# Feed-forward gate and up products: a fourth seven-product pair, two weight pairs split by DMA cast and accumulate, new slot counts and block groups

A Trainium2 kernel in Tile, reviewed for correctness before it was run.

## The reference

~~~python
import jax, jax.numpy as jnp
from jax import lax
import numpy as np
D_MODEL = 2048
BATCH = 1
SEQ = 256
DEPTH = 1
GLA_HEADS = 4
GLA_DK = D_MODEL // 16
GLA_DV = D_MODEL // 8
GLA_GATE_RANK = 16
GLA_GATE_TAU = 16.0
GLA_CHUNK = 64
CONV_WIDTH = 4
NSA_HEADS = 8
NSA_KV_HEADS = 2
NSA_GROUP = NSA_HEADS // NSA_KV_HEADS
NSA_HEAD_DIM = 128
CMP_BLOCK = 32
CMP_STRIDE = 16
CMP_HIDDEN = 128
SEL_BLOCK = 64
SEL_TOPK = 16
WINDOW = 512
Q_BLOCK = 128
D_FF = -(-8 * D_MODEL // (3 * 256)) * 256
EPS = 1e-6
NEG = -1e30
GLA_QK = GLA_HEADS * GLA_DK
GLA_VW = GLA_HEADS * GLA_DV
GLA_QKV = 2 * GLA_QK + GLA_VW
NSA_QW = NSA_HEADS * NSA_HEAD_DIM
NSA_KVW = NSA_KV_HEADS * NSA_HEAD_DIM
MIX_WIDTH = GLA_VW + NSA_QW
PROJ_SIZES = (GLA_QKV, GLA_GATE_RANK, GLA_VW, NSA_QW, NSA_KVW, NSA_KVW, NSA_KVW, NSA_KVW, NSA_KVW, NSA_KVW, 3 * NSA_HEADS)
PROJ_WIDTH = sum(PROJ_SIZES)
kernel_name = 'hybrid_gla_nsa_block'
def rms_norm(u, g):
    uf = u.astype(jnp.float32)
    y = uf * lax.rsqrt(jnp.mean(uf * uf, axis=-1, keepdims=True) + EPS)
    return (y * g.astype(jnp.float32)).astype(u.dtype)
def causal_short_conv(u, w):
    s = u.shape[1]
    up = jnp.pad(u, ((0, 0), (CONV_WIDTH - 1, 0), (0, 0)))
    return sum(up[:, i:i + s] * w[i] for i in range(CONV_WIDTH))
def gla_mixer(q, k, v, gate_lr, out_gate, gate_w2, gate_b, norm_g):
    b_, s, _ = q.shape
    h, c = GLA_HEADS, GLA_CHUNK
    n_chunks = s // c
    log_a = jax.nn.log_sigmoid((gate_lr @ gate_w2 + gate_b).astype(jnp.float32)) / GLA_GATE_TAU
    def chunks(u, d):
        return u.reshape(b_, n_chunks, c, h, d).transpose(1, 0, 3, 2, 4)
    qc = chunks(q.astype(jnp.float32) * GLA_DK ** -0.5, GLA_DK)
    kc = chunks(k.astype(jnp.float32), GLA_DK)
    vc = chunks(v.astype(jnp.float32), GLA_DV)
    gc = chunks(log_a, GLA_DK)
    causal = jnp.tril(jnp.ones((c, c), dtype=bool))[:, :, None]
    def step(state, inp):
        qi, ki, vi, gi = inp
        b = jnp.cumsum(gi, axis=2)
        o_inter = jnp.einsum('bhtd,bhde->bhte', qi * jnp.exp(b), state)
        decay = jnp.exp(jnp.where(causal, b[:, :, :, None, :] - b[:, :, None, :, :], -jnp.inf))
        scores = jnp.einsum('bhtd,bhsd,bhtsd->bhts', qi, ki, decay)
        o_intra = jnp.einsum('bhts,bhse->bhte', scores, vi)
        b_last = b[:, :, -1:, :]
        state = (jnp.exp(b_last[:, :, 0, :])[..., None] * state
                 + jnp.einsum('bhsd,bhse->bhde', ki * jnp.exp(b_last - b), vi))
        return state, o_inter + o_intra
    state0 = jnp.zeros((b_, h, GLA_DK, GLA_DV), jnp.float32)
    _, o = lax.scan(step, state0, (qc, kc, vc, gc))
    o = o.transpose(1, 0, 3, 2, 4).reshape(b_, s, h, GLA_DV)
    o = rms_norm(o, norm_g) * jax.nn.silu(out_gate.astype(jnp.float32)).reshape(b_, s, h, GLA_DV)
    return o.reshape(b_, s, GLA_VW).astype(q.dtype)
def nsa_mixer(q, kc_raw, vc_raw, ks_raw, vs_raw, kw_raw, vw_raw, gate_logits,
              q_g, kc_g, ks_g, kw_g, k_pos, k_w1, k_w2, v_pos, v_w1, v_w2):
    b_, s, _ = q.shape
    hk, g, dh = NSA_KV_HEADS, NSA_GROUP, NSA_HEAD_DIM
    n_cmp = (s - CMP_BLOCK) // CMP_STRIDE + 1
    n_sel_blocks = s // SEL_BLOCK
    n_sel = min(SEL_TOPK, n_sel_blocks)
    scale = dh ** -0.5
    def heads(u, n):
        return u.reshape(b_, s, n, dh).transpose(0, 2, 1, 3)
    qh = rms_norm(heads(q, NSA_HEADS), q_g).reshape(b_, hk, g, s, dh)
    cmp_idx = jnp.arange(n_cmp)[:, None] * CMP_STRIDE + jnp.arange(CMP_BLOCK)[None, :]
    def compress(u, pos, w1, w2):
        blocks = u[:, :, cmp_idx] + pos
        flat = blocks.reshape(b_, hk, n_cmp, CMP_BLOCK * dh)
        return jax.nn.silu(flat @ w1) @ w2
    k_cmp = rms_norm(compress(heads(kc_raw, hk), k_pos, k_w1, k_w2), kc_g)
    v_cmp = compress(heads(vc_raw, hk), v_pos, v_w1, v_w2)
    cmp_end = jnp.arange(n_cmp) * CMP_STRIDE + CMP_BLOCK - 1
    c_start = jnp.arange(n_cmp)[:, None] * CMP_STRIDE
    s_start = jnp.arange(n_sel_blocks)[None, :] * SEL_BLOCK
    overlap = jnp.clip(jnp.minimum(c_start + CMP_BLOCK, s_start + SEL_BLOCK)
                       - jnp.maximum(c_start, s_start), 0, None).astype(jnp.float32) / CMP_STRIDE
    k_sel = rms_norm(heads(ks_raw, hk), ks_g).reshape(b_, hk, n_sel_blocks, SEL_BLOCK, dh)
    v_sel = heads(vs_raw, hk).reshape(b_, hk, n_sel_blocks, SEL_BLOCK, dh)
    win_pad = ((0, 0), (0, 0), (WINDOW, 0), (0, 0))
    k_win = jnp.pad(rms_norm(heads(kw_raw, hk), kw_g), win_pad)
    v_win = jnp.pad(heads(vw_raw, hk), win_pad)
    gates = jax.nn.sigmoid(gate_logits.astype(jnp.float32)).reshape(b_, s, hk, g, 3).transpose(0, 2, 3, 1, 4)
    gather_blocks = jax.vmap(jax.vmap(lambda blk, ix: blk[ix]))
    sel_offsets = jnp.arange(SEL_BLOCK)
    win_offsets = jnp.arange(WINDOW + Q_BLOCK)
    sel_ids = jnp.arange(n_sel_blocks)
    def query_block(s0):
        t = s0 + jnp.arange(Q_BLOCK)
        qb = lax.dynamic_slice_in_dim(qh, s0, Q_BLOCK, axis=3)
        sc = jnp.einsum('bhgqd,bhnd->bhgqn', qb, k_cmp).astype(jnp.float32) * scale
        mc = cmp_end[None, :] <= t[:, None]
        pc = jax.nn.softmax(jnp.where(mc, sc, NEG), axis=-1) * mc
        o_cmp = jnp.einsum('bhgqn,bhnd->bhgqd', pc.astype(v_cmp.dtype), v_cmp)
        imp = jnp.einsum('bhgqn,nj->bhqj', pc, overlap)
        jt = (t // SEL_BLOCK)[:, None]
        forced = (sel_ids == 0) | (sel_ids == jt) | (sel_ids == jt - 1)
        imp = jnp.where(sel_ids > jt, -jnp.inf, jnp.where(forced, jnp.inf, imp))
        _, idx = lax.top_k(imp, n_sel)
        ks = gather_blocks(k_sel, idx).reshape(b_, hk, Q_BLOCK, n_sel * SEL_BLOCK, dh)
        vs = gather_blocks(v_sel, idx).reshape(b_, hk, Q_BLOCK, n_sel * SEL_BLOCK, dh)
        kpos = (idx[..., None] * SEL_BLOCK + sel_offsets).reshape(b_, hk, Q_BLOCK, n_sel * SEL_BLOCK)
        ms = (kpos <= t[:, None])[:, :, None]
        ss = jnp.einsum('bhgqd,bhqkd->bhgqk', qb, ks).astype(jnp.float32) * scale
        ps = jax.nn.softmax(jnp.where(ms, ss, NEG), axis=-1)
        o_sel = jnp.einsum('bhgqk,bhqkd->bhgqd', ps.astype(vs.dtype), vs)
        kwb = lax.dynamic_slice_in_dim(k_win, s0, WINDOW + Q_BLOCK, axis=2)
        vwb = lax.dynamic_slice_in_dim(v_win, s0, WINDOW + Q_BLOCK, axis=2)
        wpos = s0 - WINDOW + win_offsets
        dist = t[:, None] - wpos[None, :]
        mw = (wpos[None, :] >= 0) & (dist >= 0) & (dist < WINDOW)
        sw = jnp.einsum('bhgqd,bhkd->bhgqk', qb, kwb).astype(jnp.float32) * scale
        pw = jax.nn.softmax(jnp.where(mw, sw, NEG), axis=-1)
        o_win = jnp.einsum('bhgqk,bhkd->bhgqd', pw.astype(vwb.dtype), vwb)
        gb = lax.dynamic_slice_in_dim(gates, s0, Q_BLOCK, axis=3)
        return gb[..., 0:1] * o_cmp + gb[..., 1:2] * o_sel + gb[..., 2:3] * o_win
    n_blocks = s // Q_BLOCK
    out = lax.map(query_block, jnp.arange(n_blocks) * Q_BLOCK)
    out = out.transpose(1, 0, 4, 2, 3, 5).reshape(b_, s, NSA_QW)
    return out.astype(q.dtype)
def hybrid_layer(x, attn_norm_g, w_in, gla_conv_w, gla_gate_w2, gla_gate_b, gla_norm_g,
                 nsa_q_norm_g, nsa_kc_norm_g, nsa_ks_norm_g, nsa_kw_norm_g,
                 cmp_k_pos, cmp_k_w1, cmp_k_w2, cmp_v_pos, cmp_v_w1, cmp_v_w2,
                 w_out, ffn_norm_g, w_gate, w_up, w_down):
    n = rms_norm(x, attn_norm_g)
    proj = n @ w_in
    offsets = np.cumsum(PROJ_SIZES)[:-1].tolist()
    (g_qkv, g_lr, g_out, nq, kc, vc, ks, vs, kw, vw, ng) = jnp.split(proj, offsets, axis=-1)
    g_qkv = jax.nn.silu(causal_short_conv(g_qkv, gla_conv_w))
    gq, gk, gv = jnp.split(g_qkv, [GLA_QK, 2 * GLA_QK], axis=-1)
    gla_out = gla_mixer(gq, gk, gv, g_lr, g_out, gla_gate_w2, gla_gate_b, gla_norm_g)
    nsa_out = nsa_mixer(nq, kc, vc, ks, vs, kw, vw, ng,
                        nsa_q_norm_g, nsa_kc_norm_g, nsa_ks_norm_g, nsa_kw_norm_g,
                        cmp_k_pos, cmp_k_w1, cmp_k_w2, cmp_v_pos, cmp_v_w1, cmp_v_w2)
    h = x + jnp.concatenate([gla_out, nsa_out], axis=-1) @ w_out
    m = rms_norm(h, ffn_norm_g)
    return h + (jax.nn.silu(m @ w_gate) * (m @ w_up)) @ w_down
def setup_inputs(seed: int = 0) -> dict:
    key = jax.random.key(seed)
    ks = jax.random.split(key, 22)
    def dense(k, shape, fan_in):
        return jax.random.normal(k, shape, jnp.float32) * fan_in ** -0.5
    def gain(k, d):
        return 1.0 + 0.02 * jax.random.normal(k, (DEPTH, d), jnp.float32)
    dh = NSA_HEAD_DIM
    return {
        'x': jax.random.normal(ks[0], (BATCH, SEQ, D_MODEL), jnp.float32),
        'attn_norm_g': gain(ks[1], D_MODEL),
        'w_in': dense(ks[2], (DEPTH, D_MODEL, PROJ_WIDTH), D_MODEL),
        'gla_conv_w': dense(ks[3], (DEPTH, CONV_WIDTH, GLA_QKV), CONV_WIDTH),
        'gla_gate_w2': dense(ks[4], (DEPTH, GLA_GATE_RANK, GLA_QK), GLA_GATE_RANK),
        'gla_gate_b': 0.02 * jax.random.normal(ks[5], (DEPTH, GLA_QK), jnp.float32),
        'gla_norm_g': gain(ks[6], GLA_DV),
        'nsa_q_norm_g': gain(ks[7], dh),
        'nsa_kc_norm_g': gain(ks[8], dh),
        'nsa_ks_norm_g': gain(ks[9], dh),
        'nsa_kw_norm_g': gain(ks[10], dh),
        'cmp_k_pos': 0.1 * jax.random.normal(ks[11], (DEPTH, CMP_BLOCK, dh), jnp.float32),
        'cmp_k_w1': dense(ks[12], (DEPTH, CMP_BLOCK * dh, CMP_HIDDEN), CMP_BLOCK * dh),
        'cmp_k_w2': dense(ks[13], (DEPTH, CMP_HIDDEN, dh), CMP_HIDDEN),
        'cmp_v_pos': 0.1 * jax.random.normal(ks[14], (DEPTH, CMP_BLOCK, dh), jnp.float32),
        'cmp_v_w1': dense(ks[15], (DEPTH, CMP_BLOCK * dh, CMP_HIDDEN), CMP_BLOCK * dh),
        'cmp_v_w2': dense(ks[16], (DEPTH, CMP_HIDDEN, dh), CMP_HIDDEN),
        'w_out': dense(ks[17], (DEPTH, MIX_WIDTH, D_MODEL), MIX_WIDTH),
        'ffn_norm_g': gain(ks[18], D_MODEL),
        'w_gate': dense(ks[19], (DEPTH, D_MODEL, D_FF), D_MODEL),
        'w_up': dense(ks[20], (DEPTH, D_MODEL, D_FF), D_MODEL),
        'w_down': dense(ks[21], (DEPTH, D_FF, D_MODEL), D_FF),
    }
def reference(x, attn_norm_g, w_in, gla_conv_w, gla_gate_w2, gla_gate_b, gla_norm_g,
              nsa_q_norm_g, nsa_kc_norm_g, nsa_ks_norm_g, nsa_kw_norm_g,
              cmp_k_pos, cmp_k_w1, cmp_k_w2, cmp_v_pos, cmp_v_w1, cmp_v_w2,
              w_out, ffn_norm_g, w_gate, w_up, w_down):
    for l in range(DEPTH):
        x = hybrid_layer(x, attn_norm_g[l], w_in[l], gla_conv_w[l], gla_gate_w2[l], gla_gate_b[l],
                         gla_norm_g[l], nsa_q_norm_g[l], nsa_kc_norm_g[l], nsa_ks_norm_g[l],
                         nsa_kw_norm_g[l], cmp_k_pos[l], cmp_k_w1[l], cmp_k_w2[l], cmp_v_pos[l],
                         cmp_v_w1[l], cmp_v_w2[l], w_out[l], ffn_norm_g[l], w_gate[l], w_up[l],
                         w_down[l])
    return x
_drawn_inputs = setup_inputs
def setup_inputs(seed=0):
    import zlib
    import numpy as np
    out = dict(_drawn_inputs(seed))
    spreads = {}
    factors = {'attn_norm_g': 4.508,
     'gla_gate_w2': 4.034,
     'gla_gate_b': 187.674,
     'gla_norm_g': 6.426,
     'nsa_q_norm_g': 8.0,
     'nsa_kc_norm_g': 200.0,
     'nsa_ks_norm_g': 8.0,
     'nsa_kw_norm_g': 8.0,
     'cmp_k_pos': 8.0,
     'ffn_norm_g': 13.061,
     'cmp_v_pos': 8.0}
    for name, (base, spread) in spreads.items():
        noise = np.random.default_rng([zlib.crc32(name.encode()), seed]).standard_normal(out[name].shape)
        drawn = base * np.exp(spread * noise) if base else spread * noise
        out[name] = __import__('jax').numpy.asarray(drawn.astype(out[name].dtype))
    for name, factor in factors.items():
        out[name] = (out[name] * factor).astype(out[name].dtype)
    return out
~~~

## The kernel before

This version passed the check below.

Parts that the change does not touch are left out, as marked.

~~~python
from contextlib import ExitStack, nullcontext
import concourse.bass as bass
import concourse.tile as tile
from concourse import mybir
from concourse._compat import with_exitstack
from concourse.masks import make_identity
F32 = mybir.dt.float32
F32R = mybir.dt.float32r
BF16 = mybir.dt.bfloat16
AF = mybir.ActivationFunctionType
ALU = mybir.AluOpType
AX = mybir.AxisListType
P = 128
S = 256
NT = S // P
D = 2048
KT = D // P
DFF = 5632
FB = 512
NFB = DFF // FB
EPS = 1e-6
NEG = -1e30
ISQ = 128.0 ** -0.5
NCMP = 15
TAU = 16.0
WARM = (3, 2, 1)
LINE = 256
LEVELS = (0, 1, 2, 4, 8, 16, 32, 64)
NLEV = len(LEVELS)
C_LR, C_GO, C_NQ, C_KC, C_KS, C_KW, C_NG = 2048, 2064, 3088, 4112, 4624, 5136, 5648
# ... lines 31 to 35 left out
):
    nc = tc.nc
    act, mm = nc.scalar.activation, nc.tensor.matmul
    TT, TS, STT = nc.vector.tensor_tensor, nc.vector.tensor_scalar, nc.vector.scalar_tensor_tensor
    kp = ctx.enter_context(tc.tile_pool(name="kp", bufs=1))
    gp = ctx.enter_context(tc.tile_pool(name="gp", bufs=1))
    pp = ctx.enter_context(tc.tile_pool(name="pp", bufs=8, space=bass.MemoryType.PSUM))
    cp = tc.alloc_tile_pool(name="cp", bufs=1)
    s1p = tc.alloc_tile_pool(name="s1p", bufs=1)
    s2p = tc.alloc_tile_pool(name="s2p", bufs=1)
    wp = tc.alloc_tile_pool(name="wp", bufs=2)
    n_tiles = [0]
    def slot(pool, tag, bufs, align=None):
        def f(shape, dt=F32):
            n_tiles[0] += 1
            return pool.tile([P] + list(shape), dt, tag=tag, bufs=bufs, name=f"{tag}_{n_tiles[0]}", align_bytes=align)
        return f
    g4, g2, g1, small = slot(gp, "g4", 24, LINE), slot(s2p, "g2", 13), slot(s1p, "g1", 7), slot(s1p, "sm", 12)
    def bank():
        n_tiles[0] += 1
        return pp.tile([P, 512], F32, tag="bank", name=f"bank_{n_tiles[0]}")
# ... lines 57 to 82 left out
    def weight(tag, nk, w, bufs, dt=F32R):
        n_tiles[0] += 1
        if tag == "raw":
            t = wp.tile([P, 4 * 536], dt, tag=tag, bufs=bufs, name=f"{tag}_{n_tiles[0]}")
            return t[:, :nk * w].rearrange("p (k w) -> p k w", w=w)
        line = LINE // 4
        t = wp.tile([P, 2, 9 * line], dt, tag=tag, bufs=bufs, name=f"{tag}_{n_tiles[0]}", align_bytes=LINE)
        return t[:, :nk, :w]
    def load(src, nk, w):
        r = weight("raw", nk, w, 3, F32)
        last["dma"] = nc.sync.dma_start(r, src)
        return r
    def split(r, nk, w, k0=0, fine=False):
        res = []
        for k in range(k0, nk, 2):
# ... lines 98 to 102 left out
        return res
    def fetch(mat, k0, nk, c0, w):
        return load(mat[k0 * P:(k0 + nk) * P, c0:c0 + w].rearrange("(k p) w -> p k w", p=P), nk, w)
    xv = x.rearrange("(t p) d -> p t d", p=P)
    NQ = 4
# ... lines 108 to 126 left out
    w2b = cp.tile([17, 512], F32, name="w2b")
    gng = cp.tile([P, 256], F32, name="gng")
    cw2 = cp.tile([P, 2, P], F32, name="cw2")
# ... lines 130 to 146 left out
    ident = kp.tile([P, P], F32, name="ident")
    make_identity(nc, ident)
    mhalf = kp.tile([P, 16], F32, name="mhalf")
# ... lines 150 to 154 left out
    cols = kp.tile([P, 164], F32, name="cols")
# ... lines 156 to 161 left out
    kgain = cp.tile([P, 3], F32, name="kgain")
    def cols_rest():
# ... lines 164 to 174 left out
        TS(kgain, gains[:, 1:4], gains[:, 0:1], None, ALU.mult)
    def flip(src, q, gcol, hi, lo):
        for pair in range(2):
            p = bank()
# ... lines 179 to 183 left out
            for part in range(2):
                for j in range(2):
# ... lines 186 to 189 left out
                    else:
                        STT(lo[:, k, :], v, g, f32(hi[:, k, :]), ALU.mult, ALU.subtract)
    def squares(src, q, ss):
        for t in range(NT):
            junk = g2([512])
            act(junk, src[:, t, :], AF.Square, accum_out=ss[:, t, q:q + 1])
    def rms(out, ss):
# ... lines 197 to 199 left out
        rsqrt_(out, ms)
    def chunk(banks, xh, xl, ws, first_, end, parts=((0, 512),), t_first=False):
        order = [(k, t) for k in range(4) for t in range(NT)]
        if t_first:
# ... lines 204 to 212 left out
    n_h, n_l = [], []
    def proj(c0, evac, parts=((0, 512),), start=None):
        w = parts[-1][0] + parts[-1][1]
        banks = [[bank()[:, :pw] for _ in range(NT)] for _, pw in parts]
# ... lines 217 to 228 left out
    ssx = cp.tile([P, NT, NQ], F32, name="ssx")
    rx = cp.tile([P, NT], F32, name="rx")
    rx2 = cp.tile([P, NT], F32, name="rx2")
# ... lines 232 to 258 left out
    lrT = cp.tile([17, S], F32, name="lrT")
# ... lines 260 to 277 left out
    lmask = cp.tile([P, NLEV, P], F32, name="lmask")
    cneg = cp.tile([P, 2, P], BF16, name="cneg")
    identb = cp.tile([P, P], BF16, name="identb")
    mneg = cp.tile([P, NT, NCMP], F32, name="mneg")
    mone = cp.tile([P, NT, NCMP], F32, name="mone")
# ... lines 283 to 285 left out
    def constants():
        nc.gpsimd.memset(lmask, ISQ)
        for li, l in enumerate(LEVELS):
# ... lines 289 to 293 left out
            v = lmask[:, li, :].rearrange("p (b h i) -> p b h i", h=2, i=l)
            nc.gpsimd.memset(v[:, :, 0, :], 0.0)
            affine(v[:, :, 1, :], [[-2 * l, nb], [0, l]], 0, 1)
            affine(v[:, :, 1, :], [[2 * l, nb], [0, l]], l - 1, -1)
        cnegf = g1([2, P])
        nc.gpsimd.memset(cnegf, 0.0)
        affine(cnegf, [[0, 2], [-1, P]], 0, 1, NEG)
        nc.vector.tensor_copy(cneg, cnegf)
        nc.vector.tensor_copy(identb, ident)
        nc.gpsimd.memset(mneg, 0.0)
        affine(mneg, [[P, NT], [-16, NCMP]], -31, 1, NEG)
        nc.gpsimd.memset(mone, 1.0)
        affine(mone, [[P, NT], [-16, NCMP]], -31, 1, 0.0)
    dec = {}
    def gla_gate(lr):
        dec["f"], dec["r"] = g4([4, S]), g4([4, S])
        nc.gpsimd.memset(dec["r"], 0.0)
        for _ in range(20):
            yield
# ... lines 313 to 319 left out
        for i in range(2):
            pz.append(bank())
            for h in range(2):
                c = (2 * i + h) * P
# ... lines 324 to 327 left out
        yield
        act(z, z, AF.Exp, scale=-1.0)
        for _ in range(4):
            yield
# ... lines 332 to 335 left out
        yield
    qT, kT = g4([4, S]), g4([4, S])
    v_sb = [g4([1024]) for _ in range(NT)]
    def turn_pair(src, pair):
        p = bank()
        for j in range(2):
            for t in range(NT):
                c = (2 * pair + j) * P
                transpose(p[:, j * S + t * P:j * S + (t + 1) * P], src[:, t, c:c + P])
            yield
        return p.rearrange("p (j s) -> p j s", j=2)
    def scaled(banks):
        u = g4([NT, 512])
        for t in range(NT):
            act(u[:, t, :], banks[0][t], AF.Copy, scale=rx[:, t:t + 1])
        return u
    def conv(u, ct, dst):
        for _ in range(8):
            yield
        for pair in range(2):
            ps = yield from turn_pair(u, pair)
            y = g2([2, S])
            for c in range(2):
                ch = ct + 2 * pair + c
                TS(y[:, c, :], ps[:, c, :], cw[:, 3, ch:ch + 1], None, ALU.mult)
                for i in range(1, 4):
                    STT(y[:, c, i:], ps[:, c, :S - i], cw[:, 3 - i, ch:ch + 1], y[:, c, i:], ALU.mult, ALU.add)
            yield from dst(pair, y)
    def ev_conv(ct, dst):
        def f(banks):
            urgent.append(conv(scaled(banks), ct, dst))
        return f
    def to_qk(dst):
        def f(pair, y):
            act(dst[:, 2 * pair:2 * pair + 2, :], y, AF.Silu)
            yield
        return f
    def to_v(b):
        def f(pair, y):
            act(y, y, AF.Silu)
            c0 = (4 * b + 2 * pair) * P
            for _ in range(10):
                yield
# ... lines 379 to 383 left out
            for t in range(NT):
                nc.scalar.copy(v_sb[t][:, c0:c0 + 2 * P], p[:, t * S:(t + 1) * S])
        return f
    m_h, m_l = {}, {}
    def gla_decay(hp):
        e = dec[hp] = {}
        hs = slice(2 * hp, 2 * hp + 2)
        def cut(a, l):
            return a.rearrange("p h (n r i) -> p (h n) r i", r=2, i=l)
        f_, r_, q_, k_ = (a[:, hs, :] for a in (dec["f"], dec["r"], qT, kT))
        for l in LEVELS[1:]:
            e[l] = g2([2, S])
            f, r, q, k, ev = (cut(a, l) for a in (f_, r_, q_, k_, e[l]))
            n = f.shape[1]
            act(ev[:, :, 1, :], f[:, :, 1, :], AF.Exp, scale=1.0 / TAU)
            if l > 1:
                act(ev[:, :, 0, :], r[:, :, 0, :], AF.Exp, scale=1.0 / TAU)
            yield
            yield
            TT(r[:, :, 0, :], r[:, :, 0, :], f[:, :, 1, l - 1:l].to_broadcast([P, n, l]), ALU.add)
            TT(f[:, :, 1, :], f[:, :, 1, :], f[:, :, 0, l - 1:l].to_broadcast([P, n, l]), ALU.add)
            if l > 1:
                TT(ev[:, :, 0, :], ev[:, :, 0, :], k[:, :, 0, :], ALU.mult)
            else:
                nc.vector.tensor_copy(ev[:, :, 0, :], k[:, :, 0, :])
            TT(ev[:, :, 1, :], ev[:, :, 1, :], q[:, :, 1, :], ALU.mult)
            yield
            yield
        off = e["off"] = g2([2, S])
        for b, (a, m) in enumerate(((r_, k_), (f_, q_))):
            tb = slice(b * P, (b + 1) * P)
            act(off[:, :, tb], a[:, :, tb], AF.Exp, scale=1.0 / TAU)
            TT(off[:, :, tb], off[:, :, tb], m[:, :, tb], ALU.mult)
        yield
    def gla_scores(h, b, res):
        tb = slice(b * P, (b + 1) * P)
        m, e = g4([NLEV, P]), dec[h // 2]
        for half in range(2):
            p = bank()
            for j in range(4):
                l = LEVELS[4 * half + j]
                u, w = (e[l][:, h % 2, tb],) * 2 if l else (kT[:, h, tb], qT[:, h, tb])
                mm(p[:, j * P:(j + 1) * P], u, w, start=True, stop=True)
                yield
            TT(m[:, 4 * half:4 * half + 4, :], p.rearrange("p (l t) -> p l t", l=4),
               lmask[:, 4 * half:4 * half + 4, :], ALU.mult)
        sc = g1([P])
        nc.vector.tensor_reduce(sc, m.rearrange("p l t -> p t l"), AX.X, ALU.add)
        res["s"] = sc
    def gla_out(h, r0, r1):
# ... lines 434 to 437 left out
        sof = g1([P])
        act(sof, pof[:, 0:P], AF.Copy, scale=ISQ)
        ve = slice(h * 256, (h + 1) * 256)
        po = bank()
        mm(po[:, 0:256], r0["s"], v_sb[0][:, ve], start=True, stop=True)
# ... lines 443 to 446 left out
        yield
        ss = small([NT])
        for t in range(NT):
            junk = g1([256])
            act(junk, po[:, t * 256:(t + 1) * 256], AF.Square, accum_out=ss[:, t:t + 1])
        ro = small([NT])
        TS(ro, ss, 1.0 / 256, EPS, ALU.mult, ALU.add)
        rsqrt_(ro, ro)
        y = g2([NT, 256])
        gv = slice((h % 2) * 256, (h % 2 + 1) * 256)
        for t in range(NT):
            STT(y[:, t, :], po[:, t * 256:(t + 1) * 256], ro[:, t:t + 1], gng, ALU.mult, ALU.mult)
            TT(y[:, t, :], y[:, t, :], gout[h // 2][:, t, gv], ALU.mult)
        urgent.append(gla_turn(h, y))
    def gla_turn(h, y):
        for _ in range(20):
            yield
        if h % 2 == 0:
            m_h[h // 2], m_l[h // 2] = g4([4, S], F32R), g4([4, S], F32R)
        p = bank()
        for j in range(2):
            for t in range(NT):
                transpose(p[:, j * S + t * P:j * S + (t + 1) * P], y[:, t, j * P:(j + 1) * P])
            yield
        put_mix(h // 2, slice(2 * (h % 2), 2 * (h % 2) + 2), slice(0, S), p.rearrange("p (j s) -> p j s", j=2))
    def in_parts(hi, lo, ps):
        act(hi, ps, AF.Copy)
        TT(lo, ps, f32(hi), ALU.subtract)
    def put_mix(i, js, ts, ps):
        in_parts(m_h[i][:, js, ts], m_l[i][:, js, ts], ps)
    def gla_mix():
        units = [(h, b) for h in range(4) for b in range(NT)]
# ... lines 479 to 481 left out
        for i, (h, b) in enumerate(units):
# ... lines 483 to 486 left out
            for _ in gla_scores(h, b, res[h, b]):
                yield
                next(nxt, None)
            if b == 0 and h > 0:
                yield from gla_out(h - 1, res[h - 1, 0], res[h - 1, 1])
        for _ in range(7):
# ... lines 493 to 495 left out
    def ev_kc(banks):
        urgent.append(turn_kc(scaled(banks)))
    def turn_kc(u):
        for _ in range(8):
            yield
        st["uT"] = g4([2, 2, S])
        for pair in range(2):
            ps = yield from turn_pair(u, pair)
            nc.scalar.copy(st["uT"][:, pair], ps)
        later.insert(1 if later else 0, compress())
    def ev_kv(br):
        def f(banks):
            if br == 0:
                for name, shape in (("kh", [2, 2, S]), ("kl", [2, 2, S]), ("vh", [2, NT, S]), ("vl", [2, NT, S])):
                    st[name] = g4(shape, F32R)
            if br == 1:
                gate = st["gate"] = cp.tile([P, NT, 24], F32, name="gate")
            for t in range(NT):
                pv = banks[1][t][:, :S]
                vh = st["vh"][:, br, t, :]
                act(vh, pv, AF.Copy, scale=rx[:, t:t + 1])
                STT(st["vl"][:, br, t, :], pv, rx[:, t:t + 1], f32(vh), ALU.mult, ALU.subtract)
                key_norm(br, t, banks[0][t])
                if br == 1:
                    gt = small([24])
                    TS(gt, banks[1][t][:, S:], rx[:, t:t + 1], -1.0, ALU.mult, ALU.mult)
                    TS(gt, gt, 80.0, None, ALU.min)
                    act(gt, gt, AF.Exp)
                    TS(gt, gt, 1.0, None, ALU.add)
                    nc.vector.reciprocal(gate[:, t, :], gt)
        return f
    def key_norm(br, t, ps):
        ss = small([2])
        for h in range(2):
            junk = g1([P])
            act(junk, ps[:, h * P:(h + 1) * P], AF.Square, accum_out=ss[:, h:h + 1])
        rk = small([2])
        TS(rk, ss, rx2[:, t:t + 1], 1.0 / 128, ALU.mult, ALU.mult)
        TS(rk, rk, EPS, None, ALU.add)
        rsqrt_(rk, rk)
        TS(rk, rk, rx[:, t:t + 1], None, ALU.mult)
        kk = g1([2, P])
        for h in range(2):
            TS(kk[:, h, :], ps[:, h * P:(h + 1) * P], rk[:, h:h + 1], None, ALU.mult)
        urgent.append(key_turn(br, t, kk))
    def key_turn(br, t, kk):
        for _ in range(12):
# ... lines 543 to 548 left out
        kh, kl = (st[name][:, br, :, t * P:(t + 1) * P] for name in ("kh", "kl"))
        act(kh, pv, AF.Copy, scale=g)
        STT(kl, pv, g, f32(kh), ALU.mult, ALU.subtract)
    kcm = cp.tile([P, 2 * NCMP], F32, name="kcm")
    vcm = [cp.tile([NCMP, 2, P], F32R, name=f"vcm{i}") for i in range(2)]
    N2 = 2 * NCMP
    def compress():
        uT = st["uT"]
        for w, w1 in enumerate((k_w1, v_w1)):
            ph = bank()
            nc.vector.memset(ph[:, :P], 0.0)
            for half in range(2):
                j0 = 16 * half
                r = load(w1[0, half * 2048:(half + 1) * 2048, :].rearrange("(j p) h -> p j h", p=P), 16, P)
                blk = g2([16, 2, NCMP])
                for h in range(2):
                    u = uT[:, w, h, j0:j0 + 240].rearrange("p (n j) -> p j n", j=16)
                    TT(blk[:, :, h, :], u, pos[:, w, j0:j0 + 16].unsqueeze(2).to_broadcast([P, 16, NCMP]), ALU.add)
                for _ in range(9):
                    yield
                for j in range(16):
                    g = 32 * (j % 4)
                    mm(ph[g:g + N2, :P], blk[:, j].rearrange("p h n -> p (h n)"), r[:, j, :], start=(half == 0 and j < 4),
                       stop=(half == 1 and j >= 12), tile_position=(0, g), skip_group_check=True)
                    if j % 16 == 15:
                        yield
# ... lines 575 to 580 left out
            hid = g1([32])
            nc.vector.tensor_reduce(hid, pt[:, :P].rearrange("p (g m) -> p m g", g=4), AX.X, ALU.add)
            act(hid, hid, AF.Silu)
            for _ in range(5):
                yield
            pk = bank()
            if w == 0:
                mm(pk[:N2, :P], hid[:, :N2], cw2[:, 0, :], start=True, stop=True)
                ss = small([1])
                junk = g1([P])
                act(junk[:N2], pk[:N2, :P], AF.Square, accum_out=ss[:N2])
                TS(ss[:N2], ss[:N2], 1.0 / 128, EPS, ALU.mult, ALU.add)
                rk = small([1])
                rsqrt_(rk[:N2], ss[:N2])
                kk = g1([P])
# ... lines 596 to 600 left out
                TS(kcm, pt[:, :N2], kgain[:, 0:1], None, ALU.mult)
            else:
                for h in range(2):
                    mm(pk[:NCMP, h * P:(h + 1) * P], hid[:, h * NCMP:(h + 1) * NCMP], cw2[:, 1, :], start=True, stop=True)
                in_parts(vcm[0], vcm[1], pk[:NCMP, :S].rearrange("p (h d) -> p h d", h=2))
            yield
    nq, sc = {}, {}
    def ev_nq(kv):
        def f(banks):
            ss = small([NT, 4])
            q = g4([NT, 512])
            for t in range(NT):
                for j in range(4):
# ... lines 614 to 616 left out
            s_ = sc[kv] = cp.tile([P, NT, 4], F32, name=f"sc{kv}")
            for t in range(NT):
                TS(s_[:, t, :], ss[:, t, :], rx2[:, t:t + 1], 1.0 / 128, ALU.mult, ALU.mult)
            TS(s_, s_, EPS, None, ALU.add)
            rsqrt_(s_.rearrange("p t h -> p (t h)"), s_.rearrange("p t h -> p (t h)"))
            for t in range(NT):
                TS(s_[:, t, :], s_[:, t, :], rx[:, t:t + 1], ISQ, ALU.mult, ALU.mult)
            urgent.append(turn_q(kv, q))
        return f
    def turn_q(kv, q):
        for _ in range(11):
            yield
        qf, qh, ql = g4([4, S]), g4([4, S], F32R), g4([4, S], F32R)
        for pair in range(2):
            js = slice(2 * pair, 2 * pair + 2)
            ps = yield from turn_pair(q, pair)
            in_parts(qh[:, js], ql[:, js], ps)
            nc.scalar.copy(qf[:, js], ps)
        nq[kv] = qf, qh, ql
    def nsa_scores(kv, t, res):
        ns, tb = (t + 1) * P, slice(t * P, (t + 1) * P)
        scv = sc[kv][:, t, :]
        qf, qh, ql = (a[:, :, tb] for a in nq[kv])
        kh, kl = (st[name][:, :, kv, :ns] for name in ("kh", "kl"))
        gv = st["gate"][:, t, 12 * kv:12 * kv + 12].rearrange("p (h b) -> p b h", b=3)
        pr = [g4([2, 2, ns]) for _ in range(2)] if t else [g4([4, 2, ns])]
        pr = [pr[j // 2][:, j % 2] if t else pr[0][:, j] for j in range(4)]
        mxs, nb, sums = small([4, 2]), small([4, 2]), small([4, 2])
        pc_ = bank()
        for j in range(4):
# ... lines 647 to 654 left out
            yield
            nc.vector.tensor_reduce(mxs[:, j, :], sv, AX.X, ALU.max)
            TS(nb[:, j, :], mxs[:, j, :], scv[:, j:j + 1], -1.0, ALU.mult, ALU.mult)
            for b in range(2):
                act(pr[j][:, b, :], sv[:, b, :], AF.Exp, bias=nb[:, j, b:b + 1], scale=scv[:, j:j + 1],
                    accum_out=sums[:, j, b:b + 1])
        c = small([4, NCMP])
        TT(c, pc_[:, :4 * NCMP].rearrange("p (h n) -> p h n", h=4), scv.unsqueeze(2).to_broadcast([P, 4, NCMP]), ALU.mult)
        TT(c, c, mneg[:, t, :].unsqueeze(1).to_broadcast([P, 4, NCMP]), ALU.add)
        mx = small([4])
        nc.vector.tensor_reduce(mx, c, AX.X, ALU.max)
        TT(c, c, mx.unsqueeze(2).to_broadcast([P, 4, NCMP]), ALU.subtract)
        act(c, c, AF.Exp)
        sm = small([4])
        nc.vector.tensor_reduce(sm, c, AX.X, ALU.add)
        nc.vector.reciprocal(sm, sm)
        TT(sm, sm, gv[:, 0, :], ALU.mult)
        TT(c, c, mone[:, t, :].unsqueeze(1).to_broadcast([P, 4, NCMP]), ALU.mult)
        TT(c, c, sm.unsqueeze(2).to_broadcast([P, 4, NCMP]), ALU.mult)
        rs = small([4, 2])
        nc.vector.reciprocal(rs, sums)
        TT(rs, rs, gv[:, 1:3, :].rearrange("p b h -> p h b"), ALU.mult)
# ... lines 677 to 680 left out
    def nsa_out(kv, t, res):
        pr, c, tb = res["pr"], res["c"], slice(t * P, (t + 1) * P)
        if t == 0:
            m_h[2 + kv], m_l[2 + kv] = g4([4, S], F32R), g4([4, S], F32R)
        todo = [None] + [(b, s_) for b in range(2) for s_ in range(t + 1)]
        pts = []
        def turn(i):
            pt = bank()
            n = P if i else NCMP
            for j in range(4):
                src = pr[j][:, todo[i][0], todo[i][1] * P:(todo[i][1] + 1) * P] if i else c[:, j, :]
                transpose(pt[:n, j * P:(j + 1) * P], src)
                if j % 2:
                    yield
            pts.append((g2([512], F32R)[:n], g2([512], F32R)[:n]))
            in_parts(*pts[i], pt[:n, :])
        po = bank()
        yield from turn(0)
        for i, at in enumerate(todo):
            if i + 1 < len(todo):
                yield from turn(i + 1)
            vh, vl = (st[v][:, at[0], at[1], kv * P:(kv + 1) * P] for v in ("vh", "vl")) if i else (v[:, kv, :] for v in vcm)
            for j, (v, p) in enumerate(((vh, pts[i][0]), (vh, pts[i][1]), (vl, pts[i][0]))):
                mm(po, v, p, start=(i == 0 and j == 0), stop=(i == len(todo) - 1 and j == 2))
                yield
        put_mix(2 + kv, slice(0, 4), tb, po.rearrange("p (j s) -> p j s", j=4))
    def nsa_mix():
        tiles = [(kv, t) for kv in range(2) for t in range(NT)]
        res = {u: {} for u in tiles}
        def ready(u):
            while u[0] not in nq:
                yield
        for i, u in enumerate(tiles):
            yield from ready(u)
            yield from nsa_scores(*u, res[u])
            if i:
                yield from nsa_out(*tiles[i - 1], res[tiles[i - 1]])
        for _ in range(2):
            yield
        yield from nsa_out(*tiles[-1], res[tiles[-1]])
    h_sb = []
    hT_h, hT_l = [], []
    ssh = kp.tile([P, NT, NQ], F32, name="ssh")
    hscale, hback = kp.tile([P, NT], F32, name="hscale"), kp.tile([P, NT], F32, name="hback")
    def w_out_half(half):
        for n in range(4):
            banks = [bank() for _ in range(NT)]
            for c in range(2):
                i = 2 * half + c
                ws = split(fetch(w_out[0], 4 * i, 4, n * 512, 512), 4, 512)
                yield from chunk([banks], m_h[i], m_l[i], ws, c == 0, c == 1)
            for t in range(NT):
                TT(h_sb[n][:, t, :], banks[t], h_sb[n][:, t, :], ALU.add)
            if half:
                hi, lo = g4([4, S], F32R), g4([4, S], F32R)
                hT_h.append(hi)
                hT_l.append(lo)
                urgent.append(turn_h(n, hi, lo))
    PAIRS7 = (0, 2, 4)
    OLD = (1, 3)
    ORDER0 = OLD + (0, 5, 2, 4, 6, 7)
    forms = {}
    turned = set()
    def pair_forms(pair, v):
        f = g2([4, P])
        a0, a1, b0, b1 = v[:, 0, :P], v[:, 0, P:], v[:, 1, :P], v[:, 1, P:]
        TT(f[:, 0], b1, a1, ALU.subtract)
        TT(f[:, 1], f[:, 0], b0, ALU.subtract)
        TT(f[:, 2], b0, b1, ALU.subtract)
        TT(f[:, 3], a0, f[:, 1], ALU.add)
        r = forms[pair] = g4([2, 4, P], F32R)
        in_parts(r[:, 0], r[:, 1], f)
    def turn_h(n, hi, lo):
        for _ in range(4 if n < 3 else 0):
            yield
        squares(h_sb[n], n, ssh)
        if n == 0:
            TS(hback, ssh[:, :, 0], 1.0 / 512, EPS, ALU.mult, ALU.add)
            rsqrt_(hscale, hback)
            TT(hback, hback, hscale, ALU.mult)
        hs = g4([NT, 512])
        for t in range(NT):
            act(hs[:, t, :], h_sb[n][:, t, :], AF.Copy, scale=hscale[:, t:t + 1])
        for pair in range(2):
            p = bank()
            for j in range(2):
                k = 2 * pair + j
                for t in range(NT):
                    transpose(p[:, j * S + t * P:j * S + (t + 1) * P], hs[:, t, k * P:(k + 1) * P])
                yield
            v = g2([2, S])
            for j in range(2):
                k = 2 * pair + j
                g = fg[:, 4 * n + k:4 * n + k + 1]
                act(v[:, j, :], p[:, j * S:(j + 1) * S], AF.Copy, scale=g)
            ks = slice(2 * pair, 2 * pair + 2)
            in_parts(hi[:, ks, :], lo[:, ks, :], v)
            turned.update((4 * n + 2 * pair, 4 * n + 2 * pair + 1))
            if 2 * n + pair in PAIRS7:
                pair_forms(2 * n + pair, v)
    rf = kp.tile([P, NT], F32, name="rf")
    fw = {}
    def ffn_pools():
        nonlocal g2, small
        for pool in (wp, s2p, s1p, cp):
            pool.release()
        fr = ctx.enter_context(tc.tile_pool(name="fr", bufs=1, reuse_waits="tile"))
        fs = ctx.enter_context(tc.tile_pool(name="fs", bufs=1, reuse_waits="tile"))
        fp = ctx.enter_context(tc.tile_pool(name="fp", bufs=1, reuse_waits="tile"))
        fw["raw"], fw["two"] = slot(fr, "fraw", 3, LINE), slot(fp, "ftwo", 4, LINE)
        g2, small = slot(fs, "f2", 10), slot(fs, "fm", 4)
    def load4(parts):
        r, at = fw["raw"]([4, 512]) if fw else weight("raw", 4, 512, 3, F32), 0
        for mat, k0, nk, c0 in parts:
            nc.sync.dma_start(r[:, at:at + nk], mat[k0 * P:(k0 + nk) * P, c0:c0 + 512].rearrange("(k p) w -> p k w", p=P))
            at += nk
        return r
    def two_parts():
        w = fw["two"]([2, 4, 512], F32R)
        return w[:, 0], w[:, 1]
    def parts_of(src):
        if not fw:
            return split(src, 4, 512)
        n = src.shape[1]
        hi, lo = two_parts()
        in_parts(hi[:, :n], lo[:, :n], src)
        return [(hi[:, k], lo[:, k]) for k in range(n)]
    def gate_up(fb, aTs, before):
        hi, lo = g4([4, S], F32R), g4([4, S], F32R)
        aTs.append((hi, lo))
        banks = {}
        todo = dict.fromkeys((1, 5, 6, 7), 3 * len(PAIRS7))
        todo.update(dict.fromkeys((2, 3, 4), 3 * len(PAIRS7) + 6 * (8 - len(PAIRS7))))
        todo[8] = 6 * (8 - len(PAIRS7))
        def product(q, a, w, k):
            if q not in banks:
                banks[q] = bank()
                new = True
            else:
                new = False
            for i, (x, m) in enumerate(((a[0], w[k][0]), (a[0], w[k][1]), (a[1], w[k][0]))):
                todo[q] -= 1
                mm(banks[q], x, m, start=new and i == 0, stop=todo[q] == 0)
        def tokens(k, t):
            assert k in turned
            return tuple(x[k // 4][:, k % 4, t * P:(t + 1) * P] for x in (hT_h, hT_l))
        order = ORDER0 if fb == 0 else range(8)
        for at, pair in enumerate(order):
            if fb == 0 and at == len(OLD):
                ffn_pools()
            a, b = 2 * pair, 2 * pair + 1
            r = load4([(m[0], a, 2, fb * FB) for m in (w_gate, w_up)])
            if pair in PAIRS7:
                w = parts_of(r[:, 0:3])
                s1, s2 = g4([2, 512]), g4([2, 512])
                TT(s1, r[:, 1:3], r[:, 3:4].to_broadcast([P, 2, 512]), ALU.add)
                TT(s2[:, 0], s1[:, 1], r[:, 1], ALU.add)
                TT(s2[:, 1], s2[:, 0], r[:, 0], ALU.add)
                f = [tuple(forms[pair][:, i, j] for i in range(2)) for j in range(4)]
                product(1, tokens(b, 0), w, 1)
                yield 2
                product(2, tokens(a, 0), w, 0)
                yield 2
                product(3, f[3], w, 2)
                yield 2
                hi_, lo_ = two_parts()
                in_parts(hi_[:, 0:2], lo_[:, 0:2], s1)
                in_parts(hi_[:, 2:4], lo_[:, 2:4], s2)
                w = [(hi_[:, k], lo_[:, k]) for k in range(4)]
                for q, x, k in ((5, f[0], 0), (7, f[2], 1), (6, f[1], 2), (4, tokens(a, 1), 3)):
                    product(q, x, w, k)
                    yield 2
            else:
                w = parts_of(r)
                for q, t, m in ((2, 0, 0), (3, 0, 1), (4, 1, 0), (8, 1, 1)):
                    for j in range(2):
                        product(q, tokens(a + j, t), w, 2 * m + j)
                        yield 2
            if pair == PAIRS7[-1]:
                q1, u, q5u, q7u, q57u = (g2([512]) for _ in range(5))
                act(q1, banks[1], AF.Copy)
                TT(u, banks[6], q1, ALU.add)
                TT(q5u, banks[5], u, ALU.subtract)
                TT(q7u, banks[7], u, ALU.add)
                TT(q57u, banks[5], q7u, ALU.subtract)
                if before is not None:
                    urgent.append(before)
        if fb == 0:
            drain(urgent)
            rms(rf, ssh)
            TT(rf, rf, hback, ALU.mult)
        gs = []
        for t, (g, gq, u_, uq) in enumerate(((q1, 2, q5u, 3), (q7u, 4, q57u, 8))):
            TT(g, banks[gq], g, ALU.add)
            act(g, g, AF.Silu, scale=rf[:, t:t + 1])
            TT(u_, banks[uq], u_, ALU.add)
            STT(g, u_, rf[:, t:t + 1], g, ALU.mult, ALU.mult)
            gs.append(g)
        turns[fb] = turn_act(gs, hi, lo)
    turns = {}
    def turn_act(gs, hi, lo):
        for t in range(NT):
            ts = slice(t * P, (t + 1) * P)
            p = bank()
            for j in range(4):
                transpose(p[:, j * P:(j + 1) * P], gs[t][:, j * P:(j + 1) * P])
                if j % 2:
                    yield
            pv = p.rearrange("p (j s) -> p j s", j=4)
            in_parts(hi[:, :, ts], lo[:, :, ts], pv)
    def down(f0, aTs, last):
        for n in range(4):
            banks = [bank() for _ in range(NT)]
            for f, (ah, al) in enumerate(aTs):
                ws = parts_of(load4([(w_down[0], 4 * (f0 + f), 4, n * 512)]))
                end = f == len(aTs) - 1
                yield from chunk([banks], ah, al, ws, f == 0, end, t_first=last and end)
            for t in range(NT):
                for c in range(0, 512, 256 if last else 512):
                    cs = slice(c, c + (256 if last else 512))
                    TT(h_sb[n][:, t, cs], banks[t][:, cs], h_sb[n][:, t, cs], ALU.add)
                    if last:
                        nc.sync.dma_start(out[t * P:(t + 1) * P, n * 512 + c:n * 512 + c + 256], h_sb[n][:, t, cs])
    drive([proj(C_LR, ev_go(0), ((0, 256), (256, 272)), first_chunk)], 2)
    constants()
    drive([proj(C_GO + 512, ev_go(1)), proj(0, ev_conv(0, to_qk(qT))), proj(512, ev_conv(4, to_qk(kT))),
           proj(1024, ev_conv(8, to_v(0))), proj(1536, ev_conv(12, to_v(1)))], 1.5)
    later.append(gla_mix())
    drive([proj(C_KC, ev_kc), proj(C_KS, ev_kv(0), ((0, 256), (256, 256))),
           proj(C_KW, ev_kv(1), ((0, 256), (256, 280))), proj(C_NQ, ev_nq(0))], 2.5)
    later.append(nsa_mix())
    drive([proj(C_NQ + 512, ev_nq(1))], 2.5)
    h_sb += [load_x(q) for q in range(NQ)]
    drive([w_out_half(0)], 2)
    drain(urgent)
    drain(later)
    drive([w_out_half(1)], 6)
    groups = [range(0, 3), range(3, 6), range(6, 9), range(9, 11)]
    for i, fbs in enumerate(groups):
        aTs = []
        for f in fbs:
            drive([gate_up(f, aTs, turns.get(f - 1) if f > fbs[0] else None)], 2 if f == 0 else 3)
        urgent.append(turns[fbs[-1]])
        drive([down(fbs[0], aTs, i == len(groups) - 1)], 3)
_INS = ['x', 'attn_norm_g', 'w_in', 'gla_conv_w', 'gla_gate_w2', 'gla_gate_b', 'gla_norm_g', 'nsa_q_norm_g',
        'nsa_kc_norm_g', 'nsa_ks_norm_g', 'nsa_kw_norm_g', 'cmp_k_pos', 'cmp_k_w1', 'cmp_k_w2', 'cmp_v_pos',
        'cmp_v_w1', 'cmp_v_w2', 'w_out', 'ffn_norm_g', 'w_gate', 'w_up', 'w_down']
def kernel(**inputs):
    import numpy as _np
    import concourse.bacc as _bacc
    import concourse.tile as _tile
    from concourse import mybir as _mybir
    from concourse.bass_utils import run_bass_kernel_spmd as _run
    nc = _bacc.Bacc("TRN2", target_bir_lowering=False, num_devices=1)
    arrays, args = {}, []
    for name in _INS:
        a = _np.ascontiguousarray(inputs[name])
        if name == 'x':
            a = a.reshape(S, D)
        arrays[f"in_{name}_dram"] = a
        args.append(nc.dram_tensor(f"in_{name}_dram", a.shape, _mybir.dt.from_np(a.dtype), kind="ExternalInput").ap())
    args.append(nc.dram_tensor("out_0_dram", (S, D), _mybir.dt.float32, kind="ExternalOutput").ap())
    with _tile.TileContext(nc) as tc:
        kernel_body(tc, *args)
    r = _run(nc, [arrays], core_ids=[0])
    return r.results[0]["out_0_dram"].reshape(1, S, D)
~~~

## The change

The change makes the gate/up stage cheaper. A fourth of the eight row pairs uses the seven-product scheme, and the weight sums of that scheme are formed in place in the loaded tile, so two temporaries go away. For pairs 1 and 6 the weights are split into high and low parts by the GpSimd DMA queue: a casting load gives the high part, ScalarE negates it, and an accumulating load adds the source to give the low part. The space freed by moving the output temporaries to 4 KiB slots pays for a fifth split-weight buffer, and the blocks are regrouped so that all live tiles fit.

~~~diff
--- before.py
+++ after.py
@@ -735,11 +735,12 @@
                 hi, lo = g4([4, S], F32R), g4([4, S], F32R)
                 hT_h.append(hi)
                 hT_l.append(lo)
                 urgent.append(turn_h(n, hi, lo))
-    PAIRS7 = (0, 2, 4)
+    PAIRS7 = (0, 2, 4, 5)
+    ADDED = (1, 6)
     OLD = (1, 3)
-    ORDER0 = OLD + (0, 5, 2, 4, 6, 7)
+    ORDER0, ORDER = OLD + (0, 5, 2, 4, 6, 7), (0, 1, 2, 3, 4, 5, 6, 7)
     forms = {}
     turned = set()
     def pair_forms(pair, v):
         f = g2([4, P])
@@ -786,16 +787,28 @@
             pool.release()
         fr = ctx.enter_context(tc.tile_pool(name="fr", bufs=1, reuse_waits="tile"))
         fs = ctx.enter_context(tc.tile_pool(name="fs", bufs=1, reuse_waits="tile"))
         fp = ctx.enter_context(tc.tile_pool(name="fp", bufs=1, reuse_waits="tile"))
-        fw["raw"], fw["two"] = slot(fr, "fraw", 3, LINE), slot(fp, "ftwo", 4, LINE)
-        g2, small = slot(fs, "f2", 10), slot(fs, "fm", 4)
+        fw["raw"], fw["two"] = slot(fr, "fraw", 3, LINE), slot(fp, "ftwo", 5, LINE)
+        g2, small = slot(fs, "f2", 2), slot(fs, "fm", 4)
     def load4(parts):
         r, at = fw["raw"]([4, 512]) if fw else weight("raw", 4, 512, 3, F32), 0
         for mat, k0, nk, c0 in parts:
             nc.sync.dma_start(r[:, at:at + nk], mat[k0 * P:(k0 + nk) * P, c0:c0 + 512].rearrange("(k p) w -> p k w", p=P))
             at += nk
         return r
+    def added(parts):
+        hi, lo = two_parts()
+        srcs, at = [], 0
+        for mat, k0, nk, c0 in parts:
+            srcs.append((slice(at, at + nk), mat[k0 * P:(k0 + nk) * P, c0:c0 + 512].rearrange("(k p) w -> p k w", p=P)))
+            at += nk
+        for u, src in srcs:
+            nc.gpsimd.dma_start(hi[:, u], src)
+        act(lo, f32(hi), AF.Copy, scale=-1.0)
+        for u, src in srcs:
+            nc.gpsimd.dma_start(lo[:, u], src, accum_op=ALU.add)
+        return [(hi[:, k], lo[:, k]) for k in range(4)]
     def two_parts():
         w = fw["two"]([2, 4, 512], F32R)
         return w[:, 0], w[:, 1]
     def parts_of(src):
@@ -823,42 +836,42 @@
                 mm(banks[q], x, m, start=new and i == 0, stop=todo[q] == 0)
         def tokens(k, t):
             assert k in turned
             return tuple(x[k // 4][:, k % 4, t * P:(t + 1) * P] for x in (hT_h, hT_l))
-        order = ORDER0 if fb == 0 else range(8)
+        order = ORDER0 if fb == 0 else ORDER
+        last7 = max(PAIRS7, key=order.index)
         for at, pair in enumerate(order):
             if fb == 0 and at == len(OLD):
                 ffn_pools()
             a, b = 2 * pair, 2 * pair + 1
-            r = load4([(m[0], a, 2, fb * FB) for m in (w_gate, w_up)])
+            src = [(m[0], a, 2, fb * FB) for m in (w_gate, w_up)]
             if pair in PAIRS7:
+                r = load4(src)
                 w = parts_of(r[:, 0:3])
-                s1, s2 = g4([2, 512]), g4([2, 512])
-                TT(s1, r[:, 1:3], r[:, 3:4].to_broadcast([P, 2, 512]), ALU.add)
-                TT(s2[:, 0], s1[:, 1], r[:, 1], ALU.add)
-                TT(s2[:, 1], s2[:, 0], r[:, 0], ALU.add)
                 f = [tuple(forms[pair][:, i, j] for i in range(2)) for j in range(4)]
                 product(1, tokens(b, 0), w, 1)
                 yield 2
                 product(2, tokens(a, 0), w, 0)
                 yield 2
                 product(3, f[3], w, 2)
                 yield 2
-                hi_, lo_ = two_parts()
-                in_parts(hi_[:, 0:2], lo_[:, 0:2], s1)
-                in_parts(hi_[:, 2:4], lo_[:, 2:4], s2)
-                w = [(hi_[:, k], lo_[:, k]) for k in range(4)]
-                for q, x, k in ((5, f[0], 0), (7, f[2], 1), (6, f[1], 2), (4, tokens(a, 1), 3)):
+                TT(r[:, 2], r[:, 2], r[:, 3], ALU.add)
+                TT(r[:, 3], r[:, 3], r[:, 1], ALU.add)
+                TT(r[:, 1], r[:, 1], r[:, 2], ALU.add)
+                TT(r[:, 0], r[:, 0], r[:, 1], ALU.add)
+                w = parts_of(r)
+                for q, x, k in ((5, f[0], 3), (7, f[2], 2), (6, f[1], 1), (4, tokens(a, 1), 0)):
                     product(q, x, w, k)
                     yield 2
             else:
-                w = parts_of(r)
+                w = added(src) if pair in ADDED and fw else parts_of(load4(src))
                 for q, t, m in ((2, 0, 0), (3, 0, 1), (4, 1, 0), (8, 1, 1)):
                     for j in range(2):
                         product(q, tokens(a + j, t), w, 2 * m + j)
                         yield 2
-            if pair == PAIRS7[-1]:
-                q1, u, q5u, q7u, q57u = (g2([512]) for _ in range(5))
+            if pair == last7:
+                gs_, us_, u = g4([2, 512]), g4([2, 512]), g2([512])
+                (q1, q7u), (q5u, q57u) = ((x[:, 0], x[:, 1]) for x in (gs_, us_))
                 act(q1, banks[1], AF.Copy)
                 TT(u, banks[6], q1, ALU.add)
                 TT(q5u, banks[5], u, ALU.subtract)
                 TT(q7u, banks[7], u, ALU.add)
@@ -914,9 +927,9 @@
     drive([w_out_half(0)], 2)
     drain(urgent)
     drain(later)
     drive([w_out_half(1)], 6)
-    groups = [range(0, 3), range(3, 6), range(6, 9), range(9, 11)]
+    groups = [range(0, 2), range(2, 4), range(4, 6), range(6, 8), range(8, 11)]
     for i, fbs in enumerate(groups):
         aTs = []
         for f in fbs:
             drive([gate_up(f, aTs, turns.get(f - 1) if f > fbs[0] else None)], 2 if f == 0 else 3)
~~~

## The check

The check is the build for the chip, then a run in the instruction-level simulator with its race detector on. The run must end, and the outputs must be finite and agree with the reference within bounds. The ways it can end:

A. it passes
B. a data race: two accesses to the same memory (SBUF, PSUM or DRAM) that nothing orders, a PSUM bank conflict among them
C. a semaphore race: a wait that different increments can meet, or an increment or clear that is not ordered with a wait and can change what the wait sees
D. deadlock or hang: instructions wait on each other for ever, whether the build finds the cycle, the simulator stops, or the run times out
E. NaN or inf turns up in an output or on the way
F. wrong values: finite, but they differ from the reference by more than the check allows
G. a read of memory that was never written or still holds another tile's data, or an access out of bounds
H. the build refuses the kernel: no space, an operand or instruction that the hardware rules do not allow, or a check of the builder such as low-precision accumulation
I. the chip stops the program with an error

## The review, before the run

**In-place sums.** `r` holds gate a, gate b, up a, up b as r0 to r3.
- The four TTs leave r[2]=r2+r3, r[3]=r1+r3, r[1]=r1+r2+r3 and r[0]=the sum of all four.
- The old `s1`/`s2` order gave banks 5, 7, 6, 4 the operands r1+r3, r2+r3, r1+r2+r3 and all. The new indices 3, 2, 1, 0 select the same ones.
- `parts_of(r[:, 0:3])` reads `r` before the TTs in code order, so Tile orders the overwrite.

**Matmul counts.** With four seven-product pairs, banks 1, 5, 6, 7 get 3·4=12 matmuls. Banks 2, 3, 4 get 12+6·4=36, and bank 8 gets 24. `todo` holds these numbers, so `stop` falls on the last one.

**Evacuation point.** `last7` is pair 4 under `ORDER0` and pair 5 under `ORDER`. Both come after every member of `PAIRS7`, so banks 1, 5, 6, 7 are complete when read.

**Block 0.** `OLD`=(1,3) has no seven-product pair, and `added` is guarded by `fw`, so pair 1 takes the old path there. `forms[5]` is made in the same generator step that marks tokens 10 and 11 turned. Pair 5 already needed those tokens at that position, after the same number of yields.

**PSUM.** After block 0, all eight banks are live from pair 1 until `last7`. `urgent.append(before)` comes after banks 1, 5, 6, 7 are read, so the transposes find a slot. Pairs 6 and 7 still give 16 yields for a `turn_act` that has four.

**g4, 24 slots.**
- Held up to block 10: 8 for `hT_h`/`hT_l`, 4 for `h_sb` (if `load_x` draws on this tag), 4 for `forms`, in all 16.
- In the three-block group, at block 10, `aTs` of 8 and 9 (4), `gs_` of 9 and 10, and `us_` of 10 make at most 23.
- Later, six `aTs` tiles and one `gs_` again make at most 23.
- Two-block groups also peak at 23. No slot cycle follows.

**f2, 2 slots.** `turn_h` holds at most `v` and `f`, with no yield between them. `gate_up` holds only `u`. All are 2 KiB.

**SBUF space.** Before, 4·16+10·2=84 KiB. After, 5·16+2·2=84 KiB. The footprint is unchanged.

**Two-block groups in `down`.** `aTs[1]` must be written during the first chunk. The old last group `range(9, 11)` already ran this way at the same rate.

**`added`, ordering.**
- The two hi DMAs cover slices 0:2 and 2:4, so the tile is fully written.
- `act(lo, f32(hi), AF.Copy, scale=-1.0)` depends on both.
- Each `accum_op=ALU.add` DMA follows the ACT write to the same bytes, and the two touch disjoint slices, so no accumulate overlaps another.
- The matmuls read after the DMAs. All of this lies on Tile tiles, so semaphores are generated.
- By pair 6 of block 0, eight earlier split tiles have passed through the five slots, so the slot reuse is ordinary.
- Rows are 512 contiguous elements, 256 runs per DMA, far from any descriptor limit.

**`added`, legality.** This deserves the least trust. The Trainium skill (DMA: Bandwidth & Descriptors) allows casting and accumulation only from GpSimd, and counts a float32r destination as a cast. The code meets that, but the second pair of DMAs casts and accumulates at once, and no line shown proves that the builder takes the combination.

**Numerics.** hi is rounded and src−hi is rounded again, as `in_parts` does. If the cast truncated, lo would still carry the remainder. A cast that left hi unrounded would lose precision, but the documented cast argues against that. One more seven-product pair adds little cancellation.

Chances: A 0.76, B 0.03, C 0.02, D 0.04, E 0.01, F 0.05, G 0.01, H 0.07, I 0.01.

Forecast: A

## The result

The version passed the check.

## An earlier try

An earlier version of this change read memory that it had not written, or went out of bounds:

~~~text
RuntimeError: Attempt to read data for sbuf tensor g4_1210_8414 (id: 938) accessed memory that's potentially conflicting with
  - g4_1177_8063 (line 51, id: 917)
~~~

From that version to this one:

~~~diff
--- before.py
+++ after.py
@@ -922,19 +922,19 @@
     drive([proj(C_KC, ev_kc), proj(C_KS, ev_kv(0), ((0, 256), (256, 256))),
            proj(C_KW, ev_kv(1), ((0, 256), (256, 280))), proj(C_NQ, ev_nq(0))], 2.5)
     later.append(nsa_mix())
     drive([proj(C_NQ + 512, ev_nq(1))], 2.5)
     h_sb += [load_x(q) for q in range(NQ)]
     drive([w_out_half(0)], 2)
     drain(urgent)
     drain(later)
     drive([w_out_half(1)], 6)
-    groups = [range(0, 2), range(2, 4), range(4, 6), range(6, 8), range(8, 10), range(10, 11)]
+    groups = [range(0, 2), range(2, 4), range(4, 6), range(6, 8), range(8, 11)]
     for i, fbs in enumerate(groups):
         aTs = []
         for f in fbs:
             drive([gate_up(f, aTs, turns.get(f - 1) if f > fbs[0] else None)], 2 if f == 0 else 3)
         urgent.append(turns[fbs[-1]])
         drive([down(fbs[0], aTs, i == len(groups) - 1)], 3)
 _INS = ['x', 'attn_norm_g', 'w_in', 'gla_conv_w', 'gla_gate_w2', 'gla_gate_b', 'gla_norm_g', 'nsa_q_norm_g',
         'nsa_kc_norm_g', 'nsa_ks_norm_g', 'nsa_kw_norm_g', 'cmp_k_pos', 'cmp_k_w1', 'cmp_k_w2', 'cmp_v_pos',
         'cmp_v_w1', 'cmp_v_w2', 'w_out', 'ffn_norm_g', 'w_gate', 'w_up', 'w_down']
~~~

## Why

**Group sizes.** The only difference between the earlier try and this version is the `groups` line, so that line decided the earlier failure.
- After the last `gate_up` of a group, the turn that writes its activations is only queued: `urgent.append(turns[fbs[-1]])`. `down` then starts, and the queued turn is stepped alongside it.
- `down` begins with `f == 0`, so its first chunk reads `aTs[0]`. In a group of two or three blocks, `aTs[0]` was written earlier through `before`, and the queued turn fills the last entry while earlier chunks run.
- With `range(10, 11)`, `aTs[0]` is the entry that the queued turn still has to write. Tile orders a read only after writes that come before it in code order.

The tile numbers agree, because `n_tiles` counts every tile made by `slot` and `bank`, as all in this stretch are.
- Take 1177 as `us_` of block 9; `u` is 1178.
- The turn of block 8 takes two banks, pair 6 one split tile, and pair 7 a raw tile and a split tile. That reaches 1183.
- `down` over two blocks makes 4·(2+2·2)=24 tiles and the turn of block 9 two banks. That reaches 1209.
- The next tile is `hi` of block 10, which is 1210.

So the message reads as block 10's `hi` read while its bytes still belonged to block 9's `us_`. The same distance recurs after any two-block group; the diff picks out block 10. In `range(8, 11)`, block 10 is `aTs[2]`, read in the third chunk.

**The added split.** Each piece of order follows from a tile access.
- `act(lo, f32(hi), AF.Copy, scale=-1.0)` follows both casting loads of `hi`, and each `accum_op=ALU.add` load follows that write. The two accumulating loads cover `0:2` and `2:4`, so they never share bytes.
- The Trainium skill (DMA: Bandwidth & Descriptors) says another DMA's write that lands between an accumulate's read and its write is lost. Overlapping slices would have left this to the order that Tile puts between the two loads (not run).

**In-place sums.** r2 becomes r2+r3, r3 becomes r1+r3, r1 becomes r1+r2+r3, and r0 becomes the sum of all four.
- The products use indices 3, 2, 1, 0 for banks 5, 7, 6, 4. Keeping the old 0, 1, 2, 3 would have given finite wrong values (not run).
- `parts_of(r[:, 0:3])` comes before the first TT, so the raw values are split first.

**Accumulation counts.** With four pairs of the scheme, banks 1, 5, 6, 7 receive 12 matmuls, banks 2, 3, 4 receive 36 and bank 8 receives 24, as `todo` says. `last7` is pair 4 in `ORDER0` and pair 5 in `ORDER`. A fixed `PAIRS7[-1]` would name pair 5, fourth in `ORDER0`, so block 0 would read the banks before pairs 2 and 4 had added to them (not run).

**Space.** Split and `f2` slots hold 4·16+10·2=84 KiB before and 5·16+2·2=84 KiB after.

The evidence does not settle three things. The body of `drive` is left out, so whether the refused read preceded every write of `hi` or only the second token tile's is open. `load_x` is left out, so the `g4` total rests on a guess about its tag. The pass also gives no margin for the numerics.

## On a chip

The simulator pass leaves open how the silicon rounds a DMA cast to float32r and how a cast joined to an accumulate rounds. The Trainium skill (DMA: Bandwidth & Descriptors) says only that such a destination casts and that both features belong to GpSimd. Any time gained is also open; nothing shown measures it.

## The review in hindsight

The forecast was right. The step nearest to the real danger was "`aTs[1]` must be written during the first chunk", closed by the fact that `range(9, 11)` already ran that way. The earlier try broke the matching condition with a one-block group, where the queued turn writes `aTs[0]` and the first chunk reads it. The review stopped short of saying that two is therefore the smallest group.

It gave least trust to the cast with accumulate, which the build and the simulator accepted.

One count was loose, without harm, and one left out a user of the slots. "Two-block groups also peak at 23" is too high on the review's own terms: 16 held, two `aTs` tiles, two `gs_` and one `us_` make 21, and the later `down` also stands at 21. And "`turn_h` holds at most `v` and `f`" skips the `junk` tiles that `squares` draws from the same `g2`. They are dead before `v` is written, so its peak of two stands.

## What to carry to other kernels

When a generator that writes a tile is queued and stepped beside its reader, check that each read comes after the writes it needs in code order, and do so for the smallest group the loop can get. A change to a list of ranges can break this with no other line touched. When sums are moved into place, write out each slot's value after every step and match it to the index its reader uses. For an accumulating DMA, find the line that orders it after the last write to its destination, and check that no other access to the same bytes can run while it is in flight.
